# Division of the weight low-part work between Pool and DVE in the feed-forward chunk blocks

A Trainium2 kernel in raw Bass, reviewed for correctness before it was run.

## The reference

~~~python
import jax, jax.numpy as jnp
from jax import lax
import numpy as np
D_MODEL = 2048
BATCH = 1
SEQ = 256
DEPTH = 2
N_A_LAYERS = max(1, DEPTH // 2)
N_B_LAYERS = DEPTH - N_A_LAYERS
D_SGU = D_MODEL
SGU_CHUNK = 128
SGU_GROUPS = 16
SGU_GROUP_DIM = D_SGU // SGU_GROUPS
HEAD_DIM = 128
N_HEADS = D_MODEL // HEAD_DIM
MOBA_BLOCK = 256
MOBA_TOPK = 3
Q_CHUNK = 8
D_FF = -(-8 * D_MODEL // (3 * 256)) * 256
EPS = 1e-6
kernel_name = "yoco_sgu_moba_hybrid"
def rms_norm(x, g):
    xf = x.astype(jnp.float32)
    y = xf * lax.rsqrt(jnp.mean(xf * xf, axis=-1, keepdims=True) + EPS)
    return (y * g.astype(jnp.float32)).astype(x.dtype)
def layer_norm(x, g, b):
    xf = x.astype(jnp.float32)
    mu = jnp.mean(xf, axis=-1, keepdims=True)
    var = jnp.mean(jnp.square(xf - mu), axis=-1, keepdims=True)
    y = (xf - mu) * lax.rsqrt(var + EPS)
    return (y * g.astype(jnp.float32) + b.astype(jnp.float32)).astype(x.dtype)
def swiglu_ffn(x, norm_g, w_gate, w_up, w_down):
    h = rms_norm(x, norm_g)
    return (jax.nn.silu(h @ w_gate) * (h @ w_up)) @ w_down
def chunked_sgu_mixer(x, norm_g, w_in, ln_g, ln_b, w_s, b_s, w_out):
    B, S, _ = x.shape
    n_chunks = S // SGU_CHUNK
    z = jax.nn.gelu(rms_norm(x, norm_g) @ w_in)
    u, v = jnp.split(z, 2, axis=-1)
    v = layer_norm(v, ln_g, ln_b)
    v = v.reshape(B, n_chunks, SGU_CHUNK, SGU_GROUPS, SGU_GROUP_DIM)
    causal = jnp.tril(jnp.ones((SGU_CHUNK, SGU_CHUNK), dtype=w_s.dtype))
    w = w_s * causal
    mixed = jnp.einsum('gts,bcsgd->bctgd', w, v) + b_s.T[None, None, :, :, None]
    gate = mixed.reshape(B, S, D_SGU)
    return (u * gate) @ w_out
def shared_kv(x, kv_norm, w_k, w_v, k_norm):
    B, S, _ = x.shape
    h = rms_norm(x, kv_norm)
    k = rms_norm((h @ w_k).reshape(B, S, N_HEADS, HEAD_DIM), k_norm).transpose(0, 2, 1, 3)
    v = (h @ w_v).reshape(B, S, N_HEADS, HEAD_DIM).transpose(0, 2, 1, 3)
    n_blocks = -(-S // MOBA_BLOCK)
    pad = n_blocks * MOBA_BLOCK - S
    k = jnp.pad(k, ((0, 0), (0, 0), (0, pad), (0, 0)))
    v = jnp.pad(v, ((0, 0), (0, 0), (0, pad), (0, 0)))
    k_blk = k.reshape(B, N_HEADS, n_blocks, MOBA_BLOCK, HEAD_DIM)
    v_blk = v.reshape(B, N_HEADS, n_blocks, MOBA_BLOCK, HEAD_DIM)
    k_mean = jnp.mean(k_blk.astype(jnp.float32), axis=3).astype(k_blk.dtype)
    return k_blk, v_blk, k_mean
def moba_attention(x, norm_g, w_q, q_norm, w_o, k_blk, v_blk, k_mean):
    B, S, _ = x.shape
    n_blocks = k_blk.shape[2]
    n_sel = min(MOBA_TOPK, n_blocks - 1)
    n_chunks = S // Q_CHUNK
    q = rms_norm((rms_norm(x, norm_g) @ w_q).reshape(B, S, N_HEADS, HEAD_DIM), q_norm)
    q = (q * (HEAD_DIM ** -0.5)).transpose(0, 2, 1, 3)
    q_c = q.reshape(B, N_HEADS, n_chunks, Q_CHUNK, HEAD_DIM).transpose(2, 0, 1, 3, 4)
    xs = (jnp.arange(n_chunks, dtype=jnp.int32), q_c)
    if n_sel > 0:
        q_block = jnp.arange(S) // MOBA_BLOCK
        gate = jnp.einsum('bhsd,bhnd->bhsn', q, k_mean).astype(jnp.float32)
        past = jnp.arange(n_blocks)[None, :] < q_block[:, None]
        gate = jnp.where(past, gate, -jnp.inf)
        top_val, top_idx = lax.top_k(gate, n_sel)
        valid = jnp.isfinite(top_val)
        to_chunks = lambda a: a.reshape(B, N_HEADS, n_chunks, Q_CHUNK, n_sel).transpose(2, 0, 1, 3, 4)
        xs = xs + (to_chunks(top_idx), to_chunks(valid))
    b_idx = jnp.arange(B)[:, None, None, None]
    h_idx = jnp.arange(N_HEADS)[None, :, None, None]
    def attend(args):
        c, qc = args[0], args[1]
        q_pos = c * Q_CHUNK + jnp.arange(Q_CHUNK)
        blk = (c * Q_CHUNK) // MOBA_BLOCK
        k_own = lax.dynamic_index_in_dim(k_blk, blk, axis=2, keepdims=False)
        v_own = lax.dynamic_index_in_dim(v_blk, blk, axis=2, keepdims=False)
        k_pos = blk * MOBA_BLOCK + jnp.arange(MOBA_BLOCK)
        s_own = jnp.einsum('bhqd,bhkd->bhqk', qc, k_own).astype(jnp.float32)
        s_own = jnp.where(k_pos[None, :] <= q_pos[:, None], s_own, -jnp.inf)
        if n_sel == 0:
            p = jax.nn.softmax(s_own, axis=-1).astype(qc.dtype)
            return jnp.einsum('bhqk,bhkd->bhqd', p, v_own)
        idx, ok = args[2], args[3]
        k_sel = k_blk[b_idx, h_idx, idx]
        v_sel = v_blk[b_idx, h_idx, idx]
        s_sel = jnp.einsum('bhqd,bhqnkd->bhqnk', qc, k_sel).astype(jnp.float32)
        s_sel = jnp.where(ok[..., None], s_sel, -jnp.inf)
        s_sel = s_sel.reshape(B, N_HEADS, Q_CHUNK, n_sel * MOBA_BLOCK)
        p = jax.nn.softmax(jnp.concatenate([s_own, s_sel], axis=-1), axis=-1).astype(qc.dtype)
        p_own = p[..., :MOBA_BLOCK]
        p_sel = p[..., MOBA_BLOCK:].reshape(B, N_HEADS, Q_CHUNK, n_sel, MOBA_BLOCK)
        return (jnp.einsum('bhqk,bhkd->bhqd', p_own, v_own)
                + jnp.einsum('bhqnk,bhqnkd->bhqd', p_sel, v_sel))
    out = lax.map(attend, xs)
    out = out.transpose(1, 0, 3, 2, 4).reshape(B, S, D_MODEL)
    return out @ w_o
def setup_inputs(seed: int = 0) -> dict:
    key = jax.random.key(seed)
    ks = iter(jax.random.split(key, 32))
    f32 = jnp.float32
    nrm = lambda shape, scale: jax.random.normal(next(ks), shape, f32) * scale
    gain = lambda shape: 1.0 + 0.02 * jax.random.normal(next(ks), shape, f32)
    return {
        "x": jax.random.normal(next(ks), (BATCH, SEQ, D_MODEL), f32),
        "a_norm": gain((N_A_LAYERS, D_MODEL)),
        "a_w_in": nrm((N_A_LAYERS, D_MODEL, 2 * D_SGU), D_MODEL ** -0.5),
        "a_ln_g": gain((N_A_LAYERS, D_SGU)),
        "a_ln_b": nrm((N_A_LAYERS, D_SGU), 0.02),
        "a_w_s": nrm((N_A_LAYERS, SGU_GROUPS, SGU_CHUNK, SGU_CHUNK), SGU_CHUNK ** -0.5),
        "a_b_s": gain((N_A_LAYERS, SGU_GROUPS, SGU_CHUNK)),
        "a_w_out": nrm((N_A_LAYERS, D_SGU, D_MODEL), D_SGU ** -0.5),
        "kv_norm": gain((D_MODEL,)),
        "w_k": nrm((D_MODEL, D_MODEL), D_MODEL ** -0.5),
        "w_v": nrm((D_MODEL, D_MODEL), D_MODEL ** -0.5),
        "k_norm": gain((HEAD_DIM,)),
        "b_norm": gain((N_B_LAYERS, D_MODEL)),
        "b_w_q": nrm((N_B_LAYERS, D_MODEL, D_MODEL), D_MODEL ** -0.5),
        "b_q_norm": gain((N_B_LAYERS, HEAD_DIM)),
        "b_w_o": nrm((N_B_LAYERS, D_MODEL, D_MODEL), D_MODEL ** -0.5),
        "ffn_norm": gain((DEPTH, D_MODEL)),
        "ffn_w_gate": nrm((DEPTH, D_MODEL, D_FF), D_MODEL ** -0.5),
        "ffn_w_up": nrm((DEPTH, D_MODEL, D_FF), D_MODEL ** -0.5),
        "ffn_w_down": nrm((DEPTH, D_FF, D_MODEL), D_FF ** -0.5),
    }
def reference(x, a_norm, a_w_in, a_ln_g, a_ln_b, a_w_s, a_b_s, a_w_out,
              kv_norm, w_k, w_v, k_norm, b_norm, b_w_q, b_q_norm, b_w_o,
              ffn_norm, ffn_w_gate, ffn_w_up, ffn_w_down):
    kv = None
    for layer in range(DEPTH):
        if layer < N_A_LAYERS:
            i = layer
            x = x + chunked_sgu_mixer(x, a_norm[i], a_w_in[i], a_ln_g[i], a_ln_b[i],
                                      a_w_s[i], a_b_s[i], a_w_out[i])
        else:
            if kv is None:
                kv = shared_kv(x, kv_norm, w_k, w_v, k_norm)
            i = layer - N_A_LAYERS
            x = x + moba_attention(x, b_norm[i], b_w_q[i], b_q_norm[i], b_w_o[i], *kv)
        x = x + swiglu_ffn(x, ffn_norm[layer], ffn_w_gate[layer], ffn_w_up[layer], ffn_w_down[layer])
    return x
_drawn_inputs = setup_inputs
def setup_inputs(seed=0):
    import zlib
    import numpy as np
    out = dict(_drawn_inputs(seed))
    spreads = {}
    factors = {'a_norm': 3.049,
     'a_ln_g': 7.11,
     'a_ln_b': 6.998,
     'a_b_s': 4.636,
     'kv_norm': 8.0,
     'k_norm': 8.0,
     'b_norm': 8.0,
     'b_q_norm': 8.0,
     'ffn_norm': 3.37}
    for name, (base, spread) in spreads.items():
        noise = np.random.default_rng([zlib.crc32(name.encode()), seed]).standard_normal(out[name].shape)
        drawn = base * np.exp(spread * noise) if base else spread * noise
        out[name] = __import__('jax').numpy.asarray(drawn.astype(out[name].dtype))
    for name, factor in factors.items():
        out[name] = (out[name] * factor).astype(out[name].dtype)
    return out
~~~

## The kernel before

This version passed the check below.

Parts that the change does not touch are left out, as marked.

~~~python
from contextlib import ExitStack
import concourse.bass as bass
from concourse import mybir
F32 = mybir.dt.float32
F32R = mybir.dt.float32r
ACT = mybir.ActivationFunctionType
ALU = mybir.AluOpType
AX_X = mybir.AxisListType.X
P = 128
CH = 512
HG = 2
RAW = 4
RING = 4
EPS = 1e-6
NEG = -1e30
LINE = 512
FIRST = 16512
SMALL = 1088
class Tally:
    def __init__(self, engine, sem):
        self.engine, self.sem = engine, sem
        self.base = self.n = self.per = 0
        self.i = None
    def inc(self, instruction):
        instruction.then_inc(self.sem, 1)
        self.n += 1
        return instruction
    def wait(self):
        count = self.base + self.n
        self.engine.wait_ge(self.sem, count if self.i is None else self.i * self.per + count)
    def enter(self, i, per, first=0):
        self.base, self.n = self.base + self.n - first * per, 0
        self.i, self.per = i, per
    def leave(self, end):
        assert self.n == self.per, (self.n, self.per)
        self.base, self.n, self.i = self.base + self.per * end, 0, None
def yoco_kernel(nc, x, a_norm, a_w_in, a_ln_g, a_ln_b, a_w_s, a_b_s, a_w_out, kv_norm, w_k, w_v, k_norm,
                b_norm, b_w_q, b_q_norm, b_w_o, ffn_norm, ffn_w_gate, ffn_w_up, ffn_w_down, out):
    _, S, D = x.shape
    F = ffn_w_gate.shape[2]
    G = a_w_s.shape[1]
    TT = S // P
    KB = D // P
    FB = F // P
    NC = D // CH
    NF = F // CH
    HPC = CH // P
    assert TT == 2 and KB == 16 and NC == 4 and G == KB and HPC == 4 and k_norm.shape[0] == P
    assert a_w_s.shape[2] == P and NF == 11
    PARTS = ((0, 4), (4, 8), (8, 11))
    HB = 4 * max(c1 - c0 for c0, c1 in PARTS)
    WINO, WINO_H = 4, 2
    DOWN_PAIRS = (0, 1)
    def items(text):
        return [(w[0], int(w[1:])) for w in text.split()]
    def loads_of(text):
        return [items(w) for w in text.split(",")]
    ORDERS = {"first": items("g2 g3 g4 g5 u2 u3 g6 s0 g7 u4 u5 s1 u6 u7"),
              "chunk": items("g4 g5 g6 s0 g7 s1 u4 s2 u5 s3 u6 u7"),
              "down 0": items("g2 g3 g4 g5 u2 u3 g6 g7 s0 u4 u5 s1 u6 u7"),
              "down 1": items("g2 g3 g4 g5 g6 g7 s0 u2 u3 u4 u5 s1 u6 u7"),
              "down middle": items("g2 g3 g4 g5 s0 u2 u3 s1 u4 u5")}
    LOADS = {"first": loads_of("g2 g3,g4 g5,u2 u3,g6 g7,s0,u4 u5,s1,u6 u7"),
             "chunk": loads_of("g4 g5,g6 g7,s0,s1,u4 u5,s2,s3,u6 u7"),
             "down 0": loads_of("g2 g3,g4 g5,u2 u3,g6 g7,s0,u4 u5,s1,u6 u7"),
             "down 1": loads_of("g2 g3,g4 g5,g6 g7,s0,u2 u3,u4 u5,s1,u6 u7"),
             "down middle": loads_of("g2 g3,g4 g5,s0,u2 u3,s1,u4 u5")}
    ADDED = {"chunk": items("g4 g5 g7 u7"), "first": [], "down 0": [], "down 1": [], "down middle": []}
    ACT_ORDERS = {"chunk": items("g4 g5 g6 g7 s0 s1 u4 s2 u5 s3 u7 u6")}
    def kind(k):
        if k[1] == "chunk":
            return "chunk" if k[2] else "first"
        return f"down {k[3]}"
    def order(k):
        return ORDERS[kind(k)]
    def loads(k):
        return LOADS[kind(k)]
    def pairs(k):
        return [q for m, q in order(k) if m == "s"]
    HG_OF, PAIR_OF, LOAD_OF, BOTH_OF, LAST_PAIR, END_OF, DOWN_HG, NUMBER = {}, {}, {}, {}, {}, {}, {}, {}
    PAIRS_BEFORE, DOWN_LOAD = {}, {}
    ADDED_HG = []
    FORMS = {}
    SLOT_READ = {0: [], 1: []}
    hg_before = {"v": 0, "u": NC * KB // HG, "wout": 2 * NC * KB // HG}
    hg, n_pair, n_both = 3 * NC * KB // HG, 0, [0] * RAW
    for layer in range(2):
        reads = SLOT_READ[layer]
        reads += [[("half group", hg - 6 + 2 * n)] for n in range(RAW)]
        for p, (c0, c1) in enumerate(PARTS):
            blocks = [(layer, "chunk", c) for c in range(c0, c1)]
            if p in DOWN_PAIRS:
                blocks += [(layer, "down", p, half) for half in range(NC // 2)]
            else:
                blocks += [None, (layer, "down", p, "middle"), None]
            for k in blocks:
                if k is None:
                    DOWN_HG.setdefault((layer, p), []).append(hg)
                    DOWN_LOAD.setdefault((layer, p), []).append(len(reads) - RAW)
                    reads += [[("half group", hg + 2 * g + 2)] for g in range(c1 - c0)]
                    hg += 2 * (c1 - c0)
                    continue
                NUMBER[k] = len(NUMBER)
                if k[2] == 0 if k[1] == "chunk" else k[3] != 1:
                    FORMS[k] = len(FORMS) + 1
                PAIRS_BEFORE[k] = n_pair
                for item in order(k):
                    if item[0] == "s":
                        PAIR_OF[k, item[1]] = n_pair
                        n_pair += 1
                    else:
                        HG_OF[k, item] = hg
                        if item in ADDED[kind(k)]:
                            ADDED_HG.append(hg)
                        hg += 1
                LAST_PAIR[k], END_OF[k] = n_pair - 1, hg
                for load in loads(k):
                    slot = len(reads) % RAW
                    n_both[slot] += len({m for m, _ in load}) > 1 or load[0][0] == "s"
                    for item in load:
                        LOAD_OF[k, item], BOTH_OF[k, item] = len(reads) - RAW, n_both[slot]
                    reads.append([("pair", PAIR_OF[k, item[1]] + 1) if item[0] == "s" else
                                  ("added", HG_OF[k, item]) if item in ADDED[kind(k)] else
                                  ("half group", HG_OF[k, item] + 1) for item in load])
        assert hg % RING == 0 and len(reads) % RAW == 0
        if layer == 0:
            hg_before["qkv"] = hg
            hg_before["wo"] = hg + 3 * NC * KB // HG
            hg = hg_before["wo"] + NC * KB // HG
    HG_END = hg
    LAYER_LOADS = len(SLOT_READ[0]) - RAW
    def n_split(n):
        return n - sum(1 for m in ADDED_HG if m < n)
    def n_neg(m):
        return ADDED_HG.index(m) + 1
    def n_added(m):
        return sum(1 for n in ADDED_HG if n <= m and n % RING == m % RING)
    qkv_split = hg_before["qkv"] - n_split(hg_before["qkv"])
    def in_slot(load):
        return load % RAW, load // RAW + 1
    batches = {"x": 0, "gated": NC, "x1": 2 * NC, "h0": 3 * NC, "x2": 3 * NC + NF, "x3": 4 * NC + NF,
               "h1": 5 * NC + NF, "out": 5 * NC + 2 * NF}
    WO_FIRST = [(c, g) for c in range(3) for g in range(3)] + [(c, 3) for c in range(3)]
    WO_BANK = (1, 2, 0, 1)
    WO_DONE = (20, 22, 24, 32)
    w_in_v = a_w_in[0, :, D:2 * D].rearrange("(k p) n -> p k n", p=P)
    w_in_u = a_w_in[0, :, 0:D].rearrange("(k p) n -> p k n", p=P)
    w_out_k = a_w_out[0, :, :].rearrange("(k p) n -> p k n", p=P)
    w_gate_k = [ffn_w_gate[n, :, :].rearrange("(k p) n -> p k n", p=P) for n in range(2)]
    w_up_k = [ffn_w_up[n, :, :].rearrange("(k p) n -> p k n", p=P) for n in range(2)]
    w_down_k = [ffn_w_down[n, :, :].rearrange("(k p) n -> p k n", p=P) for n in range(2)]
    w_v_k = w_v.rearrange("(k p) n -> p k n", p=P)
    w_k_k = w_k.rearrange("(k p) n -> p k n", p=P)
    w_q_k = b_w_q[0, :, :].rearrange("(k p) n -> p k n", p=P)
    w_o_k = b_w_o[0, :, :].rearrange("(k p) n -> p k n", p=P)
    x_tiles = x[0, :, :].rearrange("(t p) n -> p t n", p=P)
    out_tiles = out[0, :, :].rearrange("(t p) n -> p t n", p=P)
    with ExitStack() as ctx:
        def sb(name, shape, dt, scope=ctx):
            return scope.enter_context(nc.sbuf_tensor(name, shape, dt))
        def sem(name):
            return ctx.enter_context(nc.semaphore(name))
        sb("edge_low", [P, (-FIRST % LINE) // 4], F32)
        raw = sb("raw", [P, RAW, 2 * HG, CH], F32)
        w_hi = sb("w_hi", [P, RING, HG, CH], F32R)
        w_lo = sb("w_lo", [P, RING, HG, CH], F32R)
        a_hi = sb("a_hi", [P, KB, S], F32R)
        a_lo = sb("a_lo", [P, KB, S], F32R)
        res = sb("res", [P, TT, D], F32)
        stage = sb("stage", [P, TT, CH], F32)
        ident = sb("ident", [P, P], F32)
        junk_b = sb("junk_b", [P, CH], mybir.dt.bfloat16)
        gains = sb("gains", [P, 6 * KB], F32)
        head_gain = sb("head_gain", [P, 2], F32)
        sums = sb("sums", [P, 4, TT, NC], F32)
        rstd = sb("rstd", [P, 4, TT], F32)
        power = sb("power", [P, 8], F32)
        ln_stats = sb("ln_stats", [P, TT, NC, 6], F32)
        ln_mv = sb("ln_mv", [P, TT, 2], F32)
        ln_rstd = sb("ln_rstd", [P, TT], F32)
        head_ss = sb("head_ss", [P, 2, TT, HPC], F32)
        head_rs = sb("head_rs", [P, 2, TT, HPC], F32)
        neg_max = sb("neg_max", [P, TT], F32)
        row_sum = sb("row_sum", [P, TT], F32)
        row_inv = sb("row_inv", [P, TT], F32)
        sb("edge_high", [P, (-SMALL % LINE) // 4], F32)
        A_NORM, KV_NORM, B_NORM, FFN0, FFN1, B_S = (n * KB for n in range(6))
        with ExitStack() as part:
            g_hi = sb("g_hi", [P, KB, S], F32R, part)
            g_lo = sb("g_lo", [P, KB, S], F32R, part)
            v_nat = sb("v_nat", [P, TT, D], F32, part)
            ln_gain = sb("ln_gain", [P, D], F32, part)
            ln_bias = sb("ln_bias", [P, D], F32, part)
            w_sT = sb("w_sT", [P, G, P], F32, part)
            u_nat = sb("u_nat", [P, TT, CH], F32, part)
        with ExitStack() as part:
            w_s_nat = sb("w_s_nat", [P, G, P], F32, part)
            junk_a = sb("junk_a", [P, D], F32, part)
            rows = sb("rows", [5 * KB, P], F32, part)
            a_row = sb("a_row", [KB, P], F32, part)
        with ExitStack() as part:
            h_hi = sb("h_hi", [P, HB, S], F32R, part)
            h_lo = sb("h_lo", [P, HB, S], F32R, part)
            s_hi = sb("s_hi", [P, 7, CH], F32R, part)
            s_lo = sb("s_lo", [P, 7, CH], F32R, part)
            sums_b = sb("sums_b", [P, 4, CH], F32, part)
            f_hi = sb("f_hi", [P, WINO, 3 * P], F32R, part)
            f_lo = sb("f_lo", [P, WINO, 3 * P], F32R, part)
            f4_hi = sb("f4_hi", [P, WINO - 2, P], F32R, part)
            f4_lo = sb("f4_lo", [P, WINO - 2, P], F32R, part)
            fh_hi = sb("fh_hi", [P, WINO_H, 3 * P], F32R, part)
            fh_lo = sb("fh_lo", [P, WINO_H, 3 * P], F32R, part)
        with ExitStack() as part:
            sb("below", [P, 2 * HB * S + 7 * CH], F32, part)
            form_a = sb("form_a", [P, WINO, CH], F32, part)
        with ExitStack() as part:
            o_hi = sb("o_hi", [P, KB, S], F32R, part)
            o_lo = sb("o_lo", [P, KB, S], F32R, part)
            val = sb("val", [P, TT, D], F32, part)
            k_nat = sb("k_nat", [P, TT, HPC, P], F32, part)
            q_nat = sb("q_nat", [P, TT, HPC, P], F32, part)
            kT = sb("kT", [P, HPC, S], F32, part)
            qT = sb("qT", [P, HPC, S], F32, part)
            sq_nat = sb("sq_nat", [P, TT, HPC, P], F32, part)
            mask = sb("mask", [P, 3, P], F32, part)
            score = sb("score", [P, 3, P], F32, part)
            prob = sb("prob", [P, 3, P], F32, part)
            probT = sb("probT", [P, 3, P], F32, part)
        acc_pair = [ctx.enter_context(nc.psum_tensor(f"acc{s}", [P, TT, CH], F32)) for s in range(3)]
        acc = [[acc_pair[s][:, t, :] for t in range(TT)] for s in range(3)]
        tr = [ctx.enter_context(nc.psum_tensor(f"tr{j}", [P, CH], F32)) for j in range(2)]
        x_banks = [None, acc[2], acc[1], tr]
        def in_place(rows, first=0):
            return rows[:, first:first + 4:2, P:2 * P]
        def h_spare(p):
            return 0 if p in DOWN_PAIRS else 4 * (PARTS[p][1] - PARTS[p][0])
        def x0_bank(kk):
            return (tr[0][:, 0:S], tr[1][:, 0:S], acc[1][0][:, 0:S], acc[1][0][:, S:2 * S])[kk]
        raw_landed = [sem(f"raw_landed{s}") for s in range(RAW)]
        hi_split = sem("hi_split")
        lo_split = sem("lo_split")
        neg_ready, lo_added = sem("neg_ready"), [sem(f"lo_added{n}") for n in range(RING)]
        w_used = sem("w_used")
        staged = sem("staged")
        transposed = sem("transposed")
        lhs_hi = sem("lhs_hi")
        lhs_lo = sem("lhs_lo")
        res_saved = sem("res_saved")
        x_landed = [sem(f"x_landed{c}") for c in range(NC)]
        rows_landed, ws_landed, ln_landed = sem("rows_landed"), sem("ws_landed"), sem("ln_landed")
        a_row_landed, first_landed = sem("a_row_landed"), sem("first_landed")
        x0_transposed, x0_hi, x0_lo = sem("x0_transposed"), sem("x0_hi"), sem("x0_lo")
        first_hi, first_lo, x0_landed = sem("first_hi"), sem("first_lo"), sem("x0_landed")
        second_landed = sem("second_landed")
        hgain_landed = sem("hgain_landed")
        ident_ready, mask_ready, ws_masked = sem("ident_ready"), sem("mask_ready"), sem("ws_masked")
        rows_transposed, gains_ready = sem("rows_transposed"), sem("gains_ready")
        sums_ready = sem("sums_ready")
        ms_ready = sem("ms_ready")
        rstd_ready = sem("rstd_ready")
        wsT_done, wsT_ready = sem("wsT_done"), sem("wsT_ready")
        v_ready, mv_ready, ln_rstd_ready, ln_done = sem("v_ready"), sem("mv_ready"), sem("ln_rstd_ready"), sem("ln_done")
        u_ready, mixed = sem("u_ready"), sem("mixed")
        silu_ready = sem("silu_ready")
        s_landed = [sem(f"s_landed{n}") for n in range(RAW)]
        s_sums, s_cast, s_split, s_used = (sem(n) for n in ("s_sums", "s_cast", "s_split", "s_used"))
        blocks_split, t24_split = sem("blocks_split"), sem("t24_split")
        p1_ready, gate_ready, part_added = sem("p1_ready"), sem("gate_ready"), sem("part_added")
# ... lines 269 to 280 left out
        def _(sp):
# ... lines 282 to 334 left out
            def gate_up(layer, c, n):
                cols = slice(c * CH, (c + 1) * CH)
                return block_loads((layer, "chunk", c), w_gate_k[layer][:, :, cols], w_up_k[layer][:, :, cols], n)
            def down(layer, p, n):
                c0, c1 = PARTS[p]
                if p in DOWN_PAIRS:
                    for half in range(NC // 2):
                        w = [w_down_k[layer][:, 4 * c0:4 * c1, c * CH:(c + 1) * CH] for c in (2 * half, 2 * half + 1)]
                        n = block_loads((layer, "down", p, half), *w, n)
                    return n
                for c in (0, NC - 1):
# ... lines 346 to 351 left out
                    if c == 0:
                        w = [w_down_k[layer][:, 4 * c0:4 * c1, m * CH:(m + 1) * CH] for m in (1, 2)]
                        n = block_loads((layer, "down", p, "middle"), *w, n)
                return n
            def feed_forward(layer):
                n = RAW
                for p, (c0, c1) in enumerate(PARTS):
                    for c in range(c0, c1):
                        n = gate_up(layer, c, n)
                    n = down(layer, p, n)
            feed_forward(0)
            base = hg_before["qkv"] - qkv_split
# ... lines 364 to 387 left out
        def _(pool):
# ... lines 389 to 422 left out
            def add_raw(layer):
                for k in (k for k in NUMBER if k[0] == layer):
                    for item in order(k):
                        if item not in ADDED[kind(k)]:
                            continue
                        load, = [w for w in loads(k) if item in w]
# ... lines 429 to 445 left out
        def _(act):
# ... lines 447 to 607 left out
            def feed_forward(layer, norm, last_save, last_lhs):
# ... lines 609 to 613 left out
                def silu(c):
                    act.wait_ge(gate_ready, NUMBER[layer, "chunk", c] + 1)
                    act.wait_ge(rstd_ready, norm + 1)
                    for t in range(TT):
# ... lines 618 to 636 left out
                for p, (c0, c1) in enumerate(PARTS):
                    for c in range(c0, c1):
                        k = layer, "chunk", c
                        if c == 0:
                            hooks = {("g", 5): [lambda: forms_hi_part(FORMS[k], f_hi, in_place(a_hi), f4_hi)], ("u", 3): [last_lhs],
                                     ("s", 0): [last_save]}
                        elif c > c0:
                            hooks = {("g", 5): [lambda: read_p1((layer, "chunk", c - 1))], ("g", 6): [lambda: silu(c - 1)],
                                     ("s", 0): [lambda: hidden_hi(c - 1, c0)]}
                        else:
                            hooks = {("g", 5): [lambda: read_p1((layer, "down", p - 1, 1))]}
                        block_hi(k, hooks)
                    k = layer, "chunk", c1 - 1
                    if p in DOWN_PAIRS:
                        block_hi((layer, "down", p, 0),
                                 {("g", 3): [lambda: read_p1(k)], ("g", 4): [lambda: silu(c1 - 1)],
                                  ("u", 2): [lambda: hidden_hi(c1 - 1, c0)],
                                  ("u", 3): [lambda: forms_hi_part(FORMS[layer, "down", p, 0], fh_hi, in_place(h_hi))]})
                        block_hi((layer, "down", p, 1), {("g", 3): [lambda: read_p1((layer, "down", p, 0))]})
                        continue
                    def plain_columns(c, hooks):
# ... lines 658 to 664 left out
                    def x2_hi(c):
                        lhs_hi_part(b_end + c, a_hi, HPC * c)
                    km = layer, "down", p, "middle"
                    first = {1: [lambda: read_p1(k)], 2: [lambda: silu(c1 - 1)], 3: [lambda: hidden_hi(c1 - 1, c0)]}
                    middle = {("g", 2): [lambda: forms_hi_part(FORMS[km], fh_hi, in_place(h_hi, h_spare(p)))]}
                    last = {1: [lambda: read_p1(km)]}
                    if layer == 0:
                        middle.update({("g", 5): [lambda: save(0)], ("s", 0): [lambda: x2_hi(0)]})
                        last.update({2: [lambda: save(1)], 3: [lambda: x2_hi(1)], 4: [lambda: save(2)], 5: [lambda: x2_hi(2)]})
                    plain_columns(0, first)
                    block_hi(km, middle)
                    plain_columns(NC - 1, last)
                advance(LAYER_LOADS // RAW)
# ... lines 678 to 733 left out
            def qkv_body(i, first):
# ... lines 735 to 742 left out
                for n, gain in enumerate((KV_NORM, KV_NORM, B_NORM)):
                    unit(i * 24 + (base + 8 * n), landed(0, ii, 3, n),
                         {j - 8 * n: f for j, f in hooks.items() if 8 * n <= j < 8 * n + 8}, gain=gain)
            qkv_body(0, True)
            with act.Fori(1, NC) as i:
# ... lines 748 to 764 left out
        def _(dve):
# ... lines 766 to 958 left out
            def feed_forward(layer, norm, first_hooks):
# ... lines 960 to 974 left out
                def gate_sums(c):
                    bank_sums((layer, "chunk", c), b0 + c)
                def second_sums(k):
                    dve.wait_ge(w_used, END_OF[k])
                    step.wait()
                    step.inc(nc.vector.tensor_tensor(sums_b[:, 1:3, :], acc_pair[1][:, :, :], sums_b[:, 1:3, :], ALU.add))
                def hidden(c):
                    second_sums((layer, "chunk", c))
                    dve.wait_ge(silu_ready, NF * layer + c + 1)
                    step.wait()
# ... lines 985 to 1000 left out
                def down_sums(p, half):
                    bank_sums((layer, "down", p, half), b0 + PARTS[p][1])
                def down_first(half):
                    add_columns(2 * half, stage)
                def down_second(p, half):
                    second_sums((layer, "down", p, half))
                    add_columns(2 * half + 1, sums_b[:, 1:3, :])
                before = slot_n[0]
# ... lines 1009 to 1015 left out
                def block_lo(k, hooks):
                    for item in order(k):
                        slot, _ = in_slot(LOAD_OF[k, item])
                        if item[0] == "s":
                            pair_lo(PAIR_OF[k, item[1]], slot)
                        elif item not in ADDED[kind(k)]:
                            load, = [w for w in loads(k) if item in w]
                            plain_lo(HG_OF[k, item], slot, load.index(item))
                        for work in hooks.get(item, ()):
                            work()
                for p, (c0, c1) in enumerate(PARTS):
                    added = NC * ((len(PARTS) - 1) * layer + p)
                    for c in range(c0, c1):
                        k = layer, "chunk", c
                        if c == 0:
                            hooks = {("g", 2): [lambda: forms_begin(a_hi, a_lo, WINO, PAIRS_BEFORE[k])],
# ... lines 1032 to 1049 left out
                    if p in DOWN_PAIRS:
                        k0, k1 = ((layer, "down", p, half) for half in range(2))
                        block_lo(k0, {("g", 3): [lambda: gate_sums(c1 - 1)], ("g", 4): [lambda: hidden(c1 - 1)],
                                      ("g", 5): [lambda: dve.wait_ge(staged, b0 + c1 - NC),
# ... lines 1054 to 1060 left out
                        continue
                    k = layer, "chunk", c1 - 1
                    def plain_columns(c, hooks):
                        for j in range(2 * (c1 - c0)):
# ... lines 1065 to 1070 left out
                    def middle_sums():
                        if layer == 0:
                            dve.wait_ge(res_saved, NC + 1)
                        bank_sums(km, b_end + 1 if layer == 0 else b0 + c1)
                    k = layer, "chunk", c1 - 1
                    km = layer, "down", p, "middle"
                    end = DOWN_HG[layer, p][0] + 2 * (c1 - c0)
                    first = {1: [lambda: gate_sums(c1 - 1)], 2: [lambda: hidden(c1 - 1)], 3: [lambda: hidden_lo(c1 - 1, c0)],
                             4: [lambda: dve.wait_ge(staged, b0 + c1 - NC),
                                 lambda: forms_begin(h_hi, h_lo, WINO_H, PAIRS_BEFORE[km]), lambda: forms_next(WINO_H)],
                             5: [lambda: forms_end(WINO_H)]}
                    middle = {("g", 2): [lambda: forms_lo_part(FORMS[km], fh_hi, fh_lo, in_place(h_hi, h_spare(p)), in_place(h_lo, h_spare(p)))],
                              ("g", 4): [lambda: dve.wait_ge(forms_lo, FORMS[km]), lambda: sums(km, 0)],
                              ("u", 3): [lambda: sums(km, 1)]}
                    if layer == 0:
                        middle.update({("g", 3): [lambda: add_residual(end, 0, b_end, NC, bank=2, norm=norm)],
                                       ("s", 0): [lambda: x2_lo(0)]})
                        last = {1: [middle_sums, lambda: x2_columns(1, stage)],
                                2: [lambda: second_sums(km), lambda: x2_columns(2, sums_b[:, 1:3, :])],
                                3: [lambda: x2_lo(1)], 5: [lambda: x2_lo(2)]}
                    else:
                        middle[("g", 3)] = [lambda: add_residual(end, 0, 0, 0, in_place=True, bank=2, norm=norm)]
                        last = {1: [middle_sums, lambda: add_columns(1, stage, staged)],
                                2: [lambda: second_sums(km), lambda: add_columns(2, sums_b[:, 1:3, :], staged)]}
                    plain_columns(0, first)
                    block_lo(km, middle)
                    plain_columns(NC - 1, last)
                advance(LAYER_LOADS // RAW)
# ... lines 1099 to 1149 left out
            def qkv_body(i, first):
# ... lines 1151 to 1158 left out
                for n, gain in enumerate((KV_NORM, KV_NORM, B_NORM)):
                    unit(i * 24 + (base + 8 * n),
                         {j - 8 * n: f for j, f in hooks.items() if 8 * n <= j < 8 * n + 8}, gain=gain)
            qkv_body(0, True)
            dve.wait_ge(mask_ready, 2)
# ... lines 1164 to 1191 left out
        def _(pe):
# ... lines 1193 to 1354 left out
            def feed_forward(layer):
# ... lines 1356 to 1375 left out
                for p, (c0, c1) in enumerate(PARTS):
# ... lines 1377 to 1389 left out
                    for c in range(c0, c1):
                        k = layer, "chunk", c
                        hooks = {}
                        if c == 0:
# ... lines 1394 to 1398 left out
                        elif c > c0:
                            waits = {("g", 4): [lambda: pe.wait_ge(gate_ready, NUMBER[layer, "chunk", c - 1] + 1)],
                                     ("s", 0): [lambda: pe.wait_ge(staged, b0 + c - NC)]}
                            hooks = {("g", 5): [lambda: transpose_batch(b0 + c - 1)]}
                        else:
                            waits = {("g", 4): [lambda: pe.wait_ge(gate_ready, NUMBER[layer, "down", p - 1, 1] + 1)],
                                     ("s", 0): [lambda: pe.wait_ge(part_added, added - 1)]}
                        block_products(k, operands, b0 + c, waits, hooks)
                    k = layer, "chunk", c1 - 1
                    if p in DOWN_PAIRS:
                        operands = h_hi, h_lo, h_form
                        k0, k1 = ((layer, "down", p, half) for half in range(2))
                        block_products(k0, operands, b0 + c1, {
                            ("g", 2): [lambda: pe.wait_ge(gate_ready, NUMBER[k] + 1), lambda: pe.wait_ge(lhs_lo, b0 + c1 - 1)],
# ... lines 1413 to 1421 left out
                    first, last = DOWN_HG[layer, p]
                    km = layer, "down", p, "middle"
                    pe.wait_ge(gate_ready, NUMBER[k] + 1)
                    unit(first, h_hi, h_lo, 2, {1: [lambda: transpose_batch(b0 + c1 - 1)]},
# ... lines 1426 to 1481 left out
            def qkv_body(i, hooks, lhs_waits):
                for n in range(3):
# ... lines 1484 to 1490 left out
                    unit(i * 24 + (base + 8 * n), a_hi, a_lo, n,
                         {j - 8 * n: f for j, f in hooks.items() if 8 * n <= j < 8 * n + 8}, lhs_waits if n == 0 else {})
            b_last = batches["x2"] + NC - 1
            qkv_body(0, {3: [lambda: transpose_batch(b_last)]}, {0: b_last, 6: b_last + 1})
# ... lines 1495 to 1521 left out
_INS = ["x", "a_norm", "a_w_in", "a_ln_g", "a_ln_b", "a_w_s", "a_b_s", "a_w_out", "kv_norm", "w_k", "w_v", "k_norm",
        "b_norm", "b_w_q", "b_q_norm", "b_w_o", "ffn_norm", "ffn_w_gate", "ffn_w_up", "ffn_w_down"]
def kernel(**inputs):
# ... lines 1525 to 1530 left out
    for name in _INS:
        a = _np.ascontiguousarray(inputs[name])
        arrays[f"in_{name}_dram"] = a
        args.append(nc.dram_tensor(f"in_{name}_dram", a.shape, _mybir.dt.from_np(a.dtype), kind="ExternalInput").ap())
    shape = tuple(inputs["x"].shape)
    args.append(nc.dram_tensor("out_0_dram", shape, _mybir.dt.float32, kind="ExternalOutput").ap())
# ... lines 1537 to 1540 left out
~~~

## The change

The kernel splits each fp32 weight half group into a high float32r part, made on ACT, and a low remainder. In most chunk blocks, four of the eight plain half groups had their remainder made by a path through Pool. This version empties that list, so DVE makes every remainder with `plain_lo` and the extra ACT-to-Pool handover disappears. All counts derived from `ADDED` follow automatically.

~~~diff
--- before.py
+++ after.py
@@ -64,9 +64,9 @@
              "chunk": loads_of("g4 g5,g6 g7,s0,s1,u4 u5,s2,s3,u6 u7"),
              "down 0": loads_of("g2 g3,g4 g5,u2 u3,g6 g7,s0,u4 u5,s1,u6 u7"),
              "down 1": loads_of("g2 g3,g4 g5,g6 g7,s0,u2 u3,u4 u5,s1,u6 u7"),
              "down middle": loads_of("g2 g3,g4 g5,s0,u2 u3,s1,u4 u5")}
-    ADDED = {"chunk": items("g4 g5 g7 u7"), "first": [], "down 0": [], "down 1": [], "down middle": []}
+    ADDED = {"chunk": [], "first": [], "down 0": [], "down 1": [], "down middle": []}
     ACT_ORDERS = {"chunk": items("g4 g5 g6 g7 s0 s1 u4 s2 u5 s3 u7 u6")}
     def kind(k):
         if k[1] == "chunk":
             return "chunk" if k[2] else "first"
~~~

## The check

The check is the build for the chip, then a run in the instruction-level simulator with its race detector on. The run must end, and the outputs must be finite and agree with the reference within bounds. The ways it can end:

A. it passes
B. a data race: two accesses to the same memory (SBUF, PSUM or DRAM) that nothing orders, a PSUM bank conflict among them
C. a semaphore race: a wait that different increments can meet, or an increment or clear that is not ordered with a wait and can change what the wait sees
D. deadlock or hang: instructions wait on each other for ever, whether the build finds the cycle, the simulator stops, or the run times out
E. NaN or inf turns up in an output or on the way
F. wrong values: finite, but they differ from the reference by more than the check allows
G. a read of memory that was never written or still holds another tile's data, or an access out of bounds
H. the build refuses the kernel: no space, an operand or instruction that the hardware rules do not allow, or a check of the builder such as low-precision accumulation
I. the chip stops the program with an error

## The review, before the run

**What the table drives.** `ADDED["chunk"]` held g4, g5, g7 and u7. It is now empty, so `ADDED_HG` is empty, `n_split(n)` is n, `n_added` is 0 and `qkv_split` falls from 40 to 0. `n_neg` would raise on a missing index, but only added items should reach it.

**Pool.** `add_raw` skips every item through `if item not in ADDED[kind(k)]: continue`. Nothing then increments `lo_added`, and nothing should wait on it, because no half group is classed as added any more. Safe.

**Raw slots.** Every plain entry in `SLOT_READ` becomes `("half group", HG_OF[k, item] + 1)`. DVE walks `order(k)` in `block_lo`, the same order in which `hg` is numbered. So `lo_split` rises in number order and SP's thresholds stay meaningful as counts. Load numbering, `LOAD_OF` and `BOTH_OF` do not depend on `ADDED`.

**Layout of later stages.** The number of half groups is unchanged. Layer 0's feed-forward covers 96 to 255 and qkv starts at 256. `assert hg % RING == 0` still holds.

**Deadlock.** ACT's order is not edited, and DVE only gains work. u7 (115 in layer 0, chunk 1) reuses the ring slot of g7 (111), and u6 (114) that of g6 (110). PE consumes both earlier without needing either u6 or u7. No cycle appears.

**Space and operands.** No buffer changes, and `plain_lo` already runs on g6, u4, u5 and u6 of these blocks. Safe.

**The high parts.** This place deserves the least trust. ACT has its own order for these blocks: `ACT_ORDERS = {"chunk": items("g4 g5 g6 g7 s0 s1 u4 s2 u5 s3 u7 u6")}`. DVE, PE and the numbering use `... s3 u6 u7`. The two orders disagree on the last two half groups.

Before the change this was harmless. u7 was an added item, signalled through `neg_ready` and numbered by `n_neg`, while u6 was counted in `hi_split`. Within each class ACT's order matched the numbering: g6 u4 u5 u6 for one, g4 g5 g7 u7 for the other.

Layer 0, chunk 1 shows it in numbers. Chunk 0 takes half groups 96 to 107, so chunk 1 has g4–g7 = 108–111, u4 = 112, u5 = 113, u6 = 114 and u7 = 115. The old wait for u6 was n_split(114)+1 = 114−3+1 = 112. It was met by 108 earlier splits plus g6, u4, u5 and u6 itself.

Now all eight count in `hi_split`, and ACT completes 108, 109, 110, 111, 112, 113, 115, 114. The wait for u6 becomes 115. After u5 the count is 114, and ACT's split of **u7** raises it to 115. DVE may then start `plain_lo` for u6 and read `w_hi` slot 114 % 4 = 2 while ACT has not written it, or is still writing it. PE's high-part products for u6 have the same gap.

No other wait visible closes it. In ACT's order the last item before the swapped pair is s3, so waiting for the s3 cast proves nothing about u6. The wait for u7 needs 116, which does cover u6, but DVE and PE reach it only after using u6. Engines run independent streams ordered only by semaphores (the Trainium skill, "Trainium Architecture — The Big Picture").

The pattern recurs in chunks 1 to 10 of both layers, 20 blocks. The stale contents of slot 2 are g6's high part, so the bytes are initialised and finite. An unlucky run would give a wrong remainder; the race detector should object first.

**Semaphore race.** `hi_split` is raised by ACT alone, in program order, so the wait is not ambiguous between engines. It simply names the wrong event.

**What could save it.** The bodies of `block_hi` and `plain_lo` are not shown. Safety would need ACT to ignore `ACT_ORDERS`, or a wait covering both u6 and u7. The visible helpers contain no index by ACT order, so neither is likely.

Chances: A 7%, B 80%, C 3%, D 3%, E 1%, F 4%, G 1%, H 1%, I 0%.

Forecast: B

## The result

The version failed with a data race.

~~~text
RaceCondition: Single-core race (core 0)
READ(w_hi) without proper synchronization with prior op WRITE(w_hi) which is Activation instruction #219, but this READ is only synchronized with Activation instructions through #218.
Prior Instruction I-1673 : ACT Activation wait:S[w_used]>=111 out=[dt.float32r@w_hi_set+2048:[[4096, 128], [1, 1024]]] in=[dt.float32@raw_set+6144:[[8192, 128], [1, 1024]], 0, 1, 0] func=ActivationFunctionType.Copy  update:S[hi_split]++1
Current Instruction I-4762 : DVE TensorTensor wait:S[hi_split]>=115 out=[dt.float32r@w_lo_set+2048:[[4096, 128], [1, 1024]]] in=[dt.float32@raw_set+6144:[[8192, 128], [1, 1024]], dt.float32@w_hi_set+2048:[[4096, 128], [1, 1024]]] op=AluOpType.subtract  update:S[lo_split]++1
~~~

## The repair

A later version passed the same check. Against the failing version:

~~~diff
--- before.py
+++ after.py
@@ -60,19 +60,19 @@
               "down 0": items("g2 g3 g4 g5 u2 u3 g6 g7 s0 u4 u5 s1 u6 u7"),
               "down 1": items("g2 g3 g4 g5 g6 g7 s0 u2 u3 u4 u5 s1 u6 u7"),
               "down middle": items("g2 g3 g4 g5 s0 u2 u3 s1 u4 u5")}
     LOADS = {"first": loads_of("g2 g3,g4 g5,u2 u3,g6 g7,s0,u4 u5,s1,u6 u7"),
              "chunk": loads_of("g4 g5,g6 g7,s0,s1,u4 u5,s2,s3,u6 u7"),
              "down 0": loads_of("g2 g3,g4 g5,u2 u3,g6 g7,s0,u4 u5,s1,u6 u7"),
              "down 1": loads_of("g2 g3,g4 g5,g6 g7,s0,u2 u3,u4 u5,s1,u6 u7"),
              "down middle": loads_of("g2 g3,g4 g5,s0,u2 u3,s1,u4 u5")}
     ADDED = {"chunk": [], "first": [], "down 0": [], "down 1": [], "down middle": []}
-    ACT_ORDERS = {"chunk": items("g4 g5 g6 g7 s0 s1 u4 s2 u5 s3 u7 u6")}
+    ACT_ORDERS = {"chunk": items("g4 g5 g6 g7 s0 s1 u4 s2 u5 s3 u6 u7")}
     def kind(k):
         if k[1] == "chunk":
             return "chunk" if k[2] else "first"
         return f"down {k[3]}"
     def order(k):
         return ORDERS[kind(k)]
     def loads(k):
         return LOADS[kind(k)]
     def pairs(k):
~~~

## Why

**The fault.** The change empties one list and leaves another that depended on it:

`ADDED = {"chunk": [], "first": [], ...}`

`ACT_ORDERS = {"chunk": items("g4 g5 g6 g7 s0 s1 u4 s2 u5 s3 u7 u6")}`

ACT makes the high parts in the second order, u7 before u6. Half groups are numbered from `ORDERS["chunk"]`, which ends `s3 u6 u7`. A wait on `hi_split` for half group m is a count, `n_split(m)` plus one. It names the right split for every m only if the splits counted in `hi_split` come in number order.

**Before the change.** u7 was an added item, so `n_split` left it out, and `n_neg` numbers it in a sequence of its own. The plain items counted in `hi_split` were g6, u4, u5 and u6, and ACT made them in number order. The swap at the end of ACT's order crossed two classes and disturbed neither.

**After it.** All eight items count in `hi_split`. In layer 0 the feed-forward starts at half group 96. Chunk 0 has twelve half groups, 96 to 107, so chunk 1 has g4 to g7 = 108 to 111, u4 = 112, u5 = 113, u6 = 114 and u7 = 115. DVE's wait for u6 is 114 + 1 = 115. ACT's completions leave `hi_split` at 114 after u5, then u7 makes it 115 and u6 makes it 116. The wait opens on u7, one split too early.

**The message agrees in each field.**
- The wait is `S[hi_split]>=115`.
- A ring slot of `w_hi` holds 2 × 512 = 1024 elements, so `w_hi_set+2048` is slot 2, and 114 % 4 = 2.
- A raw slot holds 2048 elements, so `raw_set+6144` is the first half of slot 3. The load `u6 u7` of chunk 1 is load 15, 15 % 4 = 3, with u6 first.
- The writer waits for `S[w_used]>=111`, which is the release of half group 110, the earlier holder of that slot.

The write is ACT instruction #219 and the read is ordered only through #218. By `ACT_ORDERS`, those are u6 and u7.

**The repair.** Its one changed line swaps the tail of `ACT_ORDERS` to `u6 u7`. ACT's plain items are then g4 g5 g6 g7 u4 u5 u6 u7, exactly number order, and the 115th increment is u6's own, raised by the instruction that wrote the slot. This cures the ordering and does not merely quiet the detector. `ADDED` stays empty in the passing version, so making every remainder on DVE was sound in itself. ACT still takes g7 before s0 where `ORDERS` has s0 first, and that version passes. That swap is between a plain item and a pair, so it leaves the order of the plain items alone.

**Not settled.** The run stopped at the first race. The same arithmetic applies to every `"chunk"` block, ten per layer, but only this one was reported. PE's waits on the high parts are not printed, so whether PE had the same gap is not shown.

## On a chip

The hazard carries over to a chip, though no chip run is shown: the Trainium skill ("Trainium Architecture — The Big Picture") says that engines run in parallel and are ordered only by semaphores, and `hi_split` here names the wrong split. If DVE reached the subtraction before ACT had finished u6, it could subtract g6's old high part, in whole or in part, and store a finite but wrong remainder. How often DVE is that early depends on timing that the code does not fix.

## The review in hindsight

The forecast was right, and the cause was named exactly. The decisive step was to compare two order lists after their class filter was removed: "The two orders disagree on the last two half groups." It then counted both versions, 112 before and 115 after, and found that "ACT's split of **u7** raises it to 115". The message repeats that count, and its offset confirms the ring slot, 114 % 4 = 2.

Showing why the old version was safe mattered as much. It explained why a swap that had passed the check became a fault without being edited.

What it says of PE went further than the printed code, as in: "PE's high-part products for u6 have the same gap." PE's waits on the high parts are left out and the run reported only DVE, so that remains an inference. It did not affect the forecast.

## What to carry to other kernels

A counting semaphore wait by itself covers an event only if the producer's order of signals puts that event within the count waited for. When a change moves items from one semaphore's count to another's, list the producer's issue order for each semaphore again and compare it with the numbering. An order table that the change leaves untouched may have been right only because two swapped items were counted separately.
